# A change to a kernel

A Trainium2 kernel in Tile. Each change is traced through the code before it is run; then its result is given, and at the end why.

## The inputs

From the reference program:

~~~python
D_MODEL = 1024
BATCH = 1
SEQ = 128
DEPTH = 2
DEC_BATCH = 1
DEC_SEQ = 512
PAST_LEN = 128
GRID_W = 64
Q_BLOCK = 128
HA = 4
DA = 64
HB = 8
KVB = 2
DB = 64
HC = 8
DC = 64
NA_ROWS = 8
NA_COLS = 16
D_FF = 4 * D_MODEL
N_BRANCH = 3
ROPE_BASE = 10000.0
EPS = 1e-6
NEG = -1e30
QA = 2 * HA * DA
KA = 2 * HA * DA
VA = HA * 2 * DA
QB = HB * DB
KB = KVB * DB
VB = KVB * DB
QC = HC * DC
KC = HC * DC
VC = HC * DC
D_IN = QA + KA + VA + QB + KB + VB + QC + KC + VC + N_BRANCH * D_MODEL
SPLIT_IDX = (QA, QA + KA, QA + KA + VA, QA + KA + VA + QB, QA + KA + VA + QB + KB,
             QA + KA + VA + QB + KB + VB, QA + KA + VA + QB + KB + VB + QC,
             QA + KA + VA + QB + KB + VB + QC + KC, QA + KA + VA + QB + KB + VB + QC + KC + VC)
OUT_A = HA * 2 * DA
OUT_B = HB * DB
OUT_C = HC * DC
kernel_name = "hybrid_diffusion_parallel_mixer_step"
~~~

The reference program's inputs, by name, type and shape:

~~~text
x_prompt: float32 [1, 128, 1024]
x_sample: float32 [1, 512, 1024]
c: float32 [1, 1024]
cache_a_k: float32 [1, 2, 128, 8, 64]
cache_a_v: float32 [1, 2, 128, 4, 128]
cache_b_k: float32 [1, 2, 128, 2, 64]
cache_b_v: float32 [1, 2, 128, 2, 64]
cache_c_k: float32 [1, 2, 128, 8, 64]
cache_c_v: float32 [1, 2, 128, 8, 64]
c_ctx: float32 [1024]
w_mod: float32 [2, 1024, 6144]
b_mod: float32 [2, 6144]
g_norm1: float32 [2, 1024]
g_norm2: float32 [2, 1024]
w_in: float32 [2, 1024, 6912]
b_gate: float32 [2, 3072]
lambda_qk: float32 [2, 4, 64]
g_subln: float32 [2, 128]
g_qnorm: float32 [2, 64]
g_knorm: float32 [2, 64]
rel_bias: float32 [2, 8, 15, 31]
w_branch_a: float32 [2, 512, 1024]
w_branch_b: float32 [2, 512, 1024]
w_branch_c: float32 [2, 512, 1024]
w_out: float32 [2, 1024, 1024]
w_ff1: float32 [2, 1024, 4096]
w_ff2: float32 [2, 4096, 1024]
g_final: float32 [1024]
~~~

## The kernel

This version passes the check below. Parts that the changes do not touch are left out, as marked.

~~~python
import math
from contextlib import ExitStack
import numpy as np
import concourse.bacc as _bacc
import concourse.bass as bass
import concourse.tile as tile
from concourse import mybir
from concourse._compat import with_exitstack
F32 = mybir.dt.float32
F32R = mybir.dt.float32r
AF = mybir.ActivationFunctionType
ALU = mybir.AluOpType
AX = mybir.AxisListType
PSUM = bass.MemoryType.PSUM
DRAM = bass.MemoryType.DRAM
P = 128
DEPTH = 2
D = 1024
KT = 8
NLAT = 512
T = 640
NU = 10
UW = 384
EPS = 1e-6
NEG = -1e30
GW = 64
ROWS = 8
CW = 768
PW = 384
HALVES = ((0, 256), (256, 640))
MLP_GROUPS = (4, 4, 4, 4, 4, 4, 4, 2, 2)
EVAC = 300
SLACK = 0
FILL = 100
LAST = 2
LAM_INIT = [0.8 - 0.6 * math.exp(-0.3 * l) for l in range(DEPTH)]
def f32(ap):
    return ap.bitcast(F32)
def f32r(ap):
    return ap.bitcast(F32R)
class Plan:
    CELL = 16
    HOP = {
        "PE": {"PE": 0, "DVE": 196, "ACT": 197, "POOL": 224, "SP": 100, "X": 0},
        "DVE": {"PE": 256, "DVE": 134, "ACT": 198, "POOL": 155, "SP": 100, "X": 0},
        "ACT": {"PE": 271, "DVE": 142, "ACT": 145, "POOL": 150, "SP": 100, "X": 0},
        "POOL": {"PE": 150, "DVE": 68, "ACT": 75, "POOL": 96, "SP": 100, "X": 0},
        "X": {"PE": 0, "DVE": 0, "ACT": 0, "POOL": 0, "SP": 0, "X": 0},
        "SP": {"PE": 0, "DVE": 0, "ACT": 0, "POOL": 0, "SP": 0, "X": 0},
    }
    def __init__(self, nc):
        self.nc = nc
        self.ops = []
        self.writer = {}
        self.readers = {}
        self.bias = 0
        self.views = {}
    def view(self, pool, scratch, place, words):
        name = f"{place}_{len(self.views)}"
        ap = scratch.tile([P, words], F32, name=name)
        old = [v for v in self.views.values() if v["place"] == place]
        gate = None
        if old:
            gate = len(self.ops)
            self.ops.append(["X", 0.0, lambda R: None, set(old[-1]["used"]), 0, 0])
        self.views[ap.name] = {"place": place, "used": [], "gate": gate, "pool": pool, "words": words, "tile": None}
        return ap
    def real(self, ap):
        if not hasattr(ap, "ap"):
            return ap
        v = self.views.get(ap.name)
        if v is None:
            return ap
        if v["tile"] is None:
            v["tile"] = v["pool"].tile([P, v["words"]], F32, tag=v["place"], name=ap.name)
        r = bass.AP(v["tile"].tensor, ap.offset, ap.ap)
        return r if ap.dtype == F32 else r.bitcast(ap.dtype)
    def cells(self, ap):
# ... lines 79 to 97 left out
        where = ap.name if v is None else v["place"]
# ... lines 99 to 104 left out
        return [(where, q, x) for q in range(q0, q1 + 1) for x in cs]
    def add(self, eng, dur, fn, outs, ins, keys_out=(), keys_in=(), nbytes=0):
        i = len(self.ops)
        preds = set()
        rc, wc = list(keys_in), list(keys_out)
        for ap in list(ins) + list(outs):
            v = self.views.get(ap.name)
            if v is not None:
                v["used"].append(i)
                if v["gate"] is not None:
                    preds.add(v["gate"])
        for ap in ins:
            rc += self.cells(ap)
        for ap in outs:
            wc += self.cells(ap)
        for c in rc:
            w = self.writer.get(c)
            if w is not None:
                preds.add(w)
            self.readers.setdefault(c, []).append(i)
        for c in wc:
            w = self.writer.get(c)
            if w is not None:
                preds.add(w)
            r = self.readers.get(c)
            if r:
                preds.update(r)
                r.clear()
            self.writer[c] = i
        preds.discard(i)
        self.ops.append((eng, dur, fn, preds, nbytes, i + self.bias))
# ... lines 136 to 150 left out
        dma = 0.0
# ... lines 152 to 193 left out
    def issue(self):
        for i in self.schedule():
            self.ops[i][2](self.real)
    @staticmethod
    def free(ap):
        n = 1
        for _, c in ap.ap[1:]:
            n *= c
        return n
    def mm(self, out, lhsT, rhs, start, stop):
        n = self.free(rhs)
        if rhs.dtype == F32R:
            d = max(n, 256) / 2.4
        else:
            d = 4 * max(n, 128) / 2.4
        self.add("PE", d, lambda R: self.nc.tensor.matmul(R(out), R(lhsT), R(rhs), start=start, stop=stop), [out], [lhsT, rhs])
    def tp(self, out, in_, ident):
        self.add("PE", 55 if in_.dtype == F32R else 108, lambda R: self.nc.tensor.transpose(R(out), R(in_), ident), [out], [in_, ident])
    def act(self, out, in_, func, bias=0.0, scale=1.0, accum=None):
        d = (61 if in_.space == PSUM else 112) / 1.2 + self.free(out) / 1.2
        kw = {"bias": bias, "scale": scale}
        ins, outs = [in_], [out]
        for v in (bias, scale):
            if hasattr(v, "ap"):
                ins.append(v)
                d += 93
        if accum is not None:
            kw["accum_out"] = accum
            outs.append(accum)
            d += 93
        self.add("ACT", d, lambda R: self.nc.scalar.activation(R(out), R(in_), func, **kw), outs, ins)
    def vec(self, name, out, ins, *args, two=False, extra=(), n=None, **kw):
        n = n or max(self.free(out), max(self.free(x) for x in ins))
        d = (66 + n * (0.5 if two else 1.0)) / 0.96 + 61 * sum(hasattr(x, "ap") for x in args)
        self.add("DVE", d, lambda R: getattr(self.nc.vector, name)(R(out), *map(R, ins), *args, **kw), [out] + list(extra),
                 list(ins) + [x for x in args if hasattr(x, "ap")])
    def tt(self, out, a, b, op):
        self.vec("tensor_tensor", out, (a, b), op)
    def ts(self, out, a, s1, s2, op0, op1):
        two = a.space != PSUM and out.space != PSUM
        self.vec("tensor_scalar", out, (a,), s1, s2, op0, op1, two=two)
    def stt(self, out, a, s, b, op0, op1):
        n = self.free(out)
        d = (66 + n) / 0.96 + (61 if hasattr(s, "ap") else 0)
        self.add("DVE", d, lambda R: self.nc.vector.scalar_tensor_tensor(R(out), R(a), s, R(b), op0, op1), [out],
                 [a, b] + ([s] if hasattr(s, "ap") else []))
    def copy(self, out, a):
        self.vec("tensor_copy", out, (a,), two=a.space != PSUM)
    def red(self, out, a, axis, op, **kw):
        self.vec("tensor_reduce", out, (a,), axis, op, **kw)
    def recip(self, out, a):
        self.vec("reciprocal", out, (a,))
    def ttr(self, out, a, b, accum):
        d = (66 + self.free(out)) / 0.96
        self.add("DVE", d, lambda R: self.nc.vector.tensor_tensor_reduce(
            out=out, in0=R(a), in1=R(b), scale=1.0, scalar=0.0, op0=ALU.mult, op1=ALU.add, accum_out=accum), [out, accum], [a, b])
    def memset(self, out, v):
        self.add("POOL", 60 + self.free(out) / 1.4, lambda R: self.nc.gpsimd.memset(R(out), v), [out], [])
    def pts(self, out, a, s1, s2, op0, op1):
        d = 100 + self.free(out) * 0.913
        for s in (s1, s2):
            if hasattr(s, "ap"):
                d += 93
        self.add("POOL", d, lambda R: self.nc.gpsimd.tensor_scalar(R(out), R(a), s1, s2, op0, op1), [out],
                 [a] + [s for s in (s1, s2) if hasattr(s, "ap")])
    def ptt(self, out, a, b, op):
        n = self.free(out)
        d = 230 + 165 * n if op == ALU.pow else 100 + 2.3 * n
        self.add("POOL", d, lambda R: self.nc.gpsimd.tensor_tensor(R(out), R(a), R(b), op), [out], [a, b])
    def dma(self, out, in_, keys_out=(), keys_in=()):
        nb = 1
        for _, c in (out if out.space != DRAM else in_).ap:
            nb *= c
        self.add("SP", 60, lambda R: self.nc.sync.dma_start(R(out), R(in_)), [out], [in_], keys_out, keys_in, nbytes=4 * nb)
class Slots:
    def __init__(self, mem, base, width, n):
        self.mem, self.width = mem, width
        self.idle = [base + i * width for i in range(n)]
    def get(self, n=None):
        b = self.idle.pop(0)
        return b, self.mem[:, b:b + (n or self.width)]
    def put(self, b):
        self.idle.append(b)
class Ring:
    def __init__(self, mem, base, width, n):
        self.mem, self.base, self.width, self.n, self.i = mem, base, width, n, 0
    def get(self, n=None):
        b = self.base + (self.i % self.n) * self.width
        self.i += 1
        return self.mem[:, b:b + (n or self.width)]
class Pieces:
    def __init__(self, places):
        self.places = places
        self.idle = list(range(len(places)))
    def get(self):
        i = self.idle.pop(0)
        return i, self.places[i]
    def put(self, i):
        self.idle.append(i)
class Bump:
    def __init__(self, mem, base, top):
        self.mem, self.at, self.top = mem, base, top
    def take(self, n):
        b = self.at
        self.at += n
        assert self.at <= self.top, (self.at, self.top)
        return b
    def tile(self, n):
        b = self.take(n)
        return self.mem[:, b:b + n]
    def ring(self, width, n):
        return Ring(self.mem, self.take(width * n), width, n)
    def slots(self, width, n):
        return Slots(self.mem, self.take(width * n), width, n)
UNIT0, UNIT1A, UNIT1B = 7040, 3840, 2048
R_WORDS = 128 + 20 * PW + 16 * T + 2 * 768 + 10 * 512
F_WORDS = 53200 - R_WORDS - UNIT0 - UNIT1A - UNIT1B
@with_exitstack
def hybrid_step(ctx: ExitStack, tc: tile.TileContext, a: dict):
    nc = tc.nc
    pool = ctx.enter_context(tc.tile_pool(name="sb", bufs=1))
    ppool = ctx.enter_context(tc.tile_pool(name="ps", bufs=1, space=PSUM))
    dpool = ctx.enter_context(tc.tile_pool(name="dr", bufs=1, space=DRAM))
    mf = pool.tile([P, F_WORDS], F32, name="mf")
    mr = pool.tile([P, R_WORDS], F32R, name="mr")
    scratch_nc = _bacc.Bacc("TRN2", target_bir_lowering=False, num_devices=1)
    scratch = ctx.enter_context(tile.TileContext(scratch_nc))
    psm = ppool.tile([P, 8, 512], F32, name="psm")
    xspill = dpool.tile([KT, P, T], F32, name="xspill")
    ospill = dpool.tile([12, P, T], F32, name="ospill")
    pl = Plan(nc)
    def view(place, words):
        with scratch.tile_pool(name="names", bufs=1) as names:
            return pl.view(pool, names, place, words)
    hybrid_plan(pl, a, mf, mr, view, psm, xspill, ospill)
    with tc.manual_schedule():
        pl.issue()
    return pl
def hybrid_plan(pl, a, mf, mr, view, psm, xspill, ospill):
    mm, tp, act, tt, ts, stt = pl.mm, pl.tp, pl.act, pl.tt, pl.ts, pl.stt
    perf, perr = Bump(mf, 0, F_WORDS), Bump(mr, 0, R_WORDS)
    identf = perf.tile(P)
    identr = perr.tile(P)
    cosT = perf.tile(256).rearrange("p (t d) -> p t d", t=4)
    sinT = perf.tile(256).rearrange("p (t d) -> p t d", t=4)
    gqk = perf.tile(DEPTH * 128).rearrange("p (l s d) -> p l s d", l=DEPTH, s=2)
    bgate = perf.tile(48).rearrange("p (l d) -> p l d", l=DEPTH)
    bmod = perf.tile(96).rearrange("p (l d) -> p l d", l=DEPTH)
    gn = perf.tile(48)[:, :40].rearrange("p (n k) -> p n k", n=5)
    gsub = perf.tile(16)[:, :DEPTH]
    nlam = perf.tile(16)[:, :DEPTH]
    rmean = perf.tile(16)[:, :1]
    mhalf = perf.tile(16)
    ccol = perf.tile(16)
    mod = [perf.tile(96).rearrange("p (d i) -> p d i", i=2) for _ in range(DEPTH)]
    nA = [perf.tile(32).rearrange("p (n k i) -> p n k i", n=2, k=8) for _ in range(DEPTH)]
    small = perf.ring(16, 64)
# ... lines 351 to 353 left out
    hh = [perr.tile(T) for _ in range(KT)]
    hl = [perr.tile(T) for _ in range(KT)]
    hpairs = list(zip(hh, hl))
    rbase, fbase = perr.at, perf.at
    def fmem():
        return Bump(mf, fbase, F_WORDS)
    def rmem():
        return Bump(mr, rbase, R_WORDS)
    fb = fmem()
    xs = [fb.tile(T) for _ in range(KT)]
    accs, tmps = fb.ring(384, 2), fb.ring(384, 4)
    wms = fb.ring(D, 2)
    junk = psm[:, 6:8].rearrange("p b n -> p (b n)")
    def banks(*ids):
        return [psm[:, i] for i in ids]
    class Banks:
        def __init__(self, ids, w=1):
            self.ids, self.w, self.i = ids, w, 0
        def get(self):
            b = self.ids[self.i % len(self.ids)]
            self.i += 1
            return psm[:, b] if self.w == 1 else psm[:, b:b + self.w]
    class Stream:
        def __init__(self):
            self.n = a["w"].shape[0] * (CW // PW)
            self.made = 0
            self.pieces = {}
            self.raw = None
            self.pos = 0
            self.where = "PD"
        def make(self, upto):
            while self.made < min(upto, self.n):
                i = self.made
                j = i % (CW // PW)
                if j == 0:
                    self.raw = raws.get()
                    pl.dma(self.raw, a["w"][i // (CW // PW)])
                src = self.raw[:, j * PW:(j + 1) * PW]
                hi, lo = whis.get(), wlos.get()
                e = self.where
                if e[0] == "A":
                    act(hi, src, AF.Copy)
                else:
                    pl.pts(hi, src, 1.0, 0.0, ALU.mult, ALU.add)
                if e[1] == "P" or (e[1] == "M" and i % 2):
                    pl.ptt(lo, src, f32(hi), ALU.subtract)
                else:
                    tt(lo, src, f32(hi), ALU.subtract)
                self.pieces[i] = (hi, lo)
                self.made += 1
        def get(self, width, ahead=4):
            c = self.pos
            self.pos += width
            i, off = divmod(c, PW)
            self.make(i + 1 + ahead)
            hi, lo = self.pieces[i]
            return hi[:, off:off + width], lo[:, off:off + width]
    ws = Stream()
    pl.dma(identf, a["ident"])
    pl.dma(ccol, a["ccol"])
    for k in range(KT):
        pl.dma(xs[k], a["x"][k])
    pl.copy(identr, identf)
    pl.memset(rmean, 1.0 / D)
    pl.memset(mhalf, -0.5)
    u0 = view("U0", UNIT0)
    u1 = view("U1A", UNIT1A)
    b0 = Bump(u1, 0, UNIT1A)
    lqk = b0.tile(DEPTH * 256).rearrange("p (l s d) -> p l s d", l=DEPTH, s=4)
    lprod = b0.tile(DEPTH * 128).rearrange("p (l s d) -> p l s d", l=DEPTH, s=2)
    lsum = b0.tile(16)[:, :2 * DEPTH].rearrange("p (l s) -> p l s", l=DEPTH)
    def conditioning(m):
        scv = m[:, :2 * D].rearrange("p (i d) -> p i d", i=2)
        sct = junk
        for i in range(2):
            pl.dma(scv[:, i], a["cvec"][i].partition_broadcast(P))
            act(sct, scv[:, i], AF.Tanh, scale=0.5)
            stt(scv[:, i], sct, 1.0, scv[:, i], ALU.add, ALU.mult)
            ts(scv[:, i], scv[:, i], 0.5, 0.0, ALU.mult, ALU.add)
        return scv
    def finish(m, src, l, part):
        tt(m, src, bmod[:, l, part * 8:part * 8 + 8].unsqueeze(2).to_broadcast([P, 8, 2]), ALU.add)
        if part in (1, 4):
            w_ = part // 4
            stt(nA[l][:, w_], m, 1.0, gn[:, 2 * l + w_, :].unsqueeze(2).to_broadcast([P, 8, 2]), ALU.add, ALU.mult)
        if part == 2:
            ts(m, m, 0.5, 0.0, ALU.mult, ALU.add)
    def first_modulation(wm, row):
        sc = small.get()
        act(sc, ccol, AF.Tanh, scale=0.5)
        stt(ccol, sc, 1.0, ccol, ALU.add, ALU.mult)
        ts(ccol, ccol, 0.5, 0.0, ALU.mult, ALU.add)
        for k in range(KT):
            w = wm.get()
            pl.dma(w, a["wmod0"][k])
            for j in range(4):
                mm(psm[0:2, j], ccol[:, 2 * k:2 * k + 2], w[:, j * 512:(j + 1) * 512], k == 0, k == KT - 1)
        for j in (2, 3, 0, 1):
            dst = row[0:2, j * 512:(j + 1) * 512]
            if j % 2:
                act(dst, psm[0:2, j], AF.Copy)
            else:
                pl.copy(dst, psm[0:2, j])
        for part, b in ((1, 6), (0, 7)):
            for k in range(8):
                c = part * D + k * P
                tp(psm[:, b, 2 * k:2 * k + 2], row[0:2, c:c + P], identf[0:2, 0:2])
            finish(mod[0][:, part * 8:part * 8 + 8, :], psm[:, b, :16].rearrange("p (k i) -> p k i", i=2), 0, part)
    def modulation(wm, scv, l, parts):
        for part in parts:
            for k in range(8):
                b = part * 8 + k
                w = (wms if wm is None else wm).get()
                pl.dma(w, a["wmod"][l, b])
                for i in range(2):
                    pl.ttr(junk, w, scv[:, i], mod[l][:, b, i:i + 1])
                yield
            m = mod[l][:, part * 8:part * 8 + 8, :]
            finish(m, m, l, part)
    def run(gen, n=None):
        for _ in range(n or 1000):
            if next(gen, gen) is gen:
                break
    def lat_prompt(lo, hi):
        r = []
        if lo < NLAT:
            r.append((lo, min(hi, NLAT), 0))
        if hi > NLAT:
            r.append((max(lo, NLAT), hi, 1))
        return r
    class Norm:
        def __init__(self, half):
            self.c0, self.c1 = HALVES[half]
            self.w = self.c1 - self.c0
            self.n = 0
            self.acc, self.tmps = accs.get(self.w), tmps
            self.bank = psm[:, 4 + half]
        def add(self, xk):
            src = xk[:, self.c0:self.c1]
            if self.n == 0:
                act(self.acc, src, AF.Square)
            else:
                sq = self.tmps.get(self.w)
                act(sq, src, AF.Square)
                tt(self.acc, self.acc, sq, ALU.add)
            self.n += 1
        def rstd(self):
            n = self.w // P
            pb, R = self.bank[:, 400:400 + n], self.bank
            for i in range(n):
                mm(pb[:, i:i + 1], self.acc[:, i * P:(i + 1) * P], rmean, True, True)
            ms, rs = small.get(), small.get()
            ts(ms[:, :n], pb, 1.0, EPS, ALU.mult, ALU.add)
            pl.ptt(rs[:, :n], ms[:, :n], mhalf[:, :n], ALU.pow)
            for i in range(n):
                mm(R[:, i * P:(i + 1) * P], rs[:, i:i + 1].to_broadcast([P, P]), identf, True, True)
            return R
        def apply(self, A, m0, his, los):
            R = self.rstd()
            c0, c1 = self.c0, self.c1
            for k in range(KT):
                v = self.tmps.get(self.w)
                tt(v, R[:, :self.w], xs[k][:, c0:c1], ALU.mult)
                for d0, d1, i in lat_prompt(c0, c1):
                    u = v[:, d0 - c0:d1 - c0]
                    ts(u, u, A[:, k, i:i + 1], m0[:, k, i:i + 1], ALU.mult, ALU.add)
                act(his[k][:, c0:c1], v, AF.Copy)
                tt(los[k][:, c0:c1], v, f32(his[k][:, c0:c1]), ALU.subtract)
        def final(self):
            R = self.rstd()
            for k in range(KT):
                v = self.tmps.get(self.w)
                stt(v, xs[k][:, self.c0:self.c1], gn[:, 4, k:k + 1], R[:, :self.w], ALU.mult, ALU.mult)
                pl.dma(a["y"][k, :, self.c0:self.c1], v)
    def product(pb, rhs, halves=(0, 1), blocks=None, ahead=6):
        outs = [pb.get() for _ in halves]
        n = len(rhs)
        if blocks is None:
            blocks = []
        for k in range(n):
            if len(blocks) <= k:
                blocks.append(ws.get(P, ahead))
            wh, wl = blocks[k]
            rh, rl = rhs[k]
            for j, (w, r) in enumerate(((wh, rh), (wh, rl), (wl, rh))):
# ... lines 539 to 542 left out
    def kind(u):
        return "A" if u < 4 else ("B" if u < 6 else "C")
    zb, tz, sb1, tb_ = Banks((0, 1)), psm[:, 2], Banks((3, 4, 5)), Banks((6, 7))
    class Pairs:
        def __init__(self):
            self.i = 0
        def get(self):
            self.i += 1
            return (psm[:, 3:5], psm[:, 3:6:2], psm[:, 4:6])[(self.i - 1) % 3]
    sb2 = Pairs()
    class Phase1:
        def __init__(self):
            b, r = fmem(), rmem()
            self.hl = r.ring(768, 2)
            self.pt = r.slots(512, 10)
            self.pp = b.slots(T, 10)
            self.bias = b.tile(2048)
            self.ck, self.cv = b.tile(256), b.tile(128)
            self.zc = b.tile(UW)
            self.tmp = b.ring(320, 5)
            u0, u1a, u1b = [f32r(view(*x)) for x in (("U0", UNIT0), ("U1A", UNIT1A), ("U1B", UNIT1B))]
            self.q = [u0[:, :2560], u1a[:, :2560]]
            self.kk = [u0[:, 2560:3840], u1a[:, 2560:3840]]
            self.v = [u0[:, 3840:5376], u1b[:, :1536], u0[:, 5376:6912]]
            self.kp = [u1b[:, 1536:1792], u1b[:, 1792:2048]]
    class Unit:
        def __init__(self, l, u, ph):
            self.l, self.u, self.k, self.p = l, u, kind(u), ph
            q, kk, v, kp = ph.q[u % 2], ph.kk[u % 2], ph.v[u % 3], ph.kp[u % 2]
            self.kp = kp.rearrange("p (h k) -> p h k", h=2)
            self.qall = q.rearrange("p (f t) -> p f t", f=4)
            if self.k == "B":
                self.q = self.qall
                self.kk = kk.rearrange("p (h k) -> p h k", h=2)
                self.v = v[:, :6 * P].rearrange("p (c d) -> p c d", c=6)
            elif self.k == "A":
                self.q = q.rearrange("p (h s t) -> p h s t", h=2, s=2)
                self.kk = kk.rearrange("p (h k) -> p h k", h=2)
                self.v = v.rearrange("p (c s d) -> p c s d", c=6, s=2)
            else:
                self.q = q.rearrange("p (h s t) -> p h s t", h=2, s=2)
                self.kk = kk.rearrange("p (h k) -> p h k", h=2)
                self.v = v.rearrange("p (c h d) -> p c h d", c=6, h=2)
        def split(self, hi, lo, src):
            act(hi, src, AF.Copy)
            tt(lo, src, f32(hi), ALU.subtract)
        def cached(self):
            l, u, p = self.l, self.u, self.p
            ck = p.ck.rearrange("p (h k) -> p h k", h=2)
            cv = p.cv
            if self.k == "A":
                pl.dma(ck, a["cak"][l, u])
                pl.dma(cv, a["cav"][l, u])
                dst = self.kk[:, :, NLAT:]
                self.split(self.v[:, 4, 0], self.v[:, 4, 1], cv)
            elif self.k == "B":
                pl.dma(ck[:, 0], a["cbk"][l, u - 4])
                pl.dma(cv[:, :64], a["cbv"][l, u - 4])
                self.split(self.v[:, 4, :64], self.v[:, 4, 64:], cv[:, :64])
                self.split(self.kk[:, 0, NLAT:], self.kk[:, 1, NLAT:], ck[:, 0])
                return
            else:
                pl.dma(ck, a["cck"][l, u - 6])
                pl.dma(cv, a["ccv"][l, u - 6])
                c2 = cv.rearrange("p (h d) -> p h d", h=2)
                self.split(self.v[:, 4, :, :64], self.v[:, 4, :, 64:], c2)
                dst = self.kk[:, :, 2 * P:3 * P]
                self.bias = p.bias.rearrange("p (h j b k) -> p h j b k", h=2, j=4, b=2)
                pl.dma(self.bias, a["bias"][l, u - 6])
            act(dst, ck, AF.Copy)
            tt(dst[64:128], ck[64:128], f32(dst[64:128]), ALU.subtract)
        def project(self, W, t):
            zbank = zb.get()
            z = zbank[:, :UW]
            c = slice(t * P, (t + 1) * P)
            pl.bias = FILL
            for k in range(KT):
                wh, wl = W[k]
                mm(z, hh[k][:, c], wh, k == 0, False)
                mm(z, hh[k][:, c], wl, False, False)
                mm(z, hl[k][:, c], wh, False, k == KT - 1)
            pl.bias = -EVAC
            p, l, u = self.p, self.l, self.u
            prompt = t == 4
            nqk = 320 if self.k == "B" else 256
            nh = nqk // 64
            src = z
            if prompt:
                zc = p.zc
                if self.k == "B":
                    act(zc[:, 320:], z[:, 320:], AF.Copy)
                else:
                    act(zc, z, AF.Copy)
                src = zc
            if self.k == "B":
                sq = p.tmp.get()
                act(sq, z[:, :320], AF.Square)
                ssum = small.get()[:, :5]
                pl.red(ssum, sq.rearrange("p (h d) -> p h d", h=5), AX.X, ALU.add)
                pl.pts(ssum, ssum, 1.0 / 64, EPS, ALU.mult, ALU.add)
                pl.ptt(ssum, ssum, mhalf[:, :5], ALU.pow)
                zn = zc if prompt else p.tmp.get()
                for h in range(5):
                    stt(zn[:, h * 64:(h + 1) * 64], z[:, h * 64:(h + 1) * 64], ssum[:, h:h + 1], gqk[:, l, h // 4, :], ALU.mult, ALU.mult)
                src = zn
            vz = (zc if prompt else z)[:, (320 if self.k == "B" else 256):384]
# ... lines 649 to 654 left out
            else:
# ... lines 656 to 658 left out
                else:
                    for s0, d0, i in ((0, 64, t), (64, 0, (t + 1) % 4)):
                        s, d = slice(s0, s0 + 64), slice(d0, d0 + 64)
                        self.split(self.v[d, i, :, :64], self.v[d, i, :, 64:], vz[s])
            if prompt:
# ... lines 664 to 707 left out
            pl.bias = 0
        def scores(self, out, h, c, kcols, pr=False):
            kk = self.kp if pr else self.kk
            if self.k == "B":
                mm(out, self.q[:, h, c], kk[:, 0, kcols], True, False)
                mm(out, self.q[:, h, c], kk[:, 1, kcols], False, True)
            else:
                mm(out, self.q[:, h, 0, c], kk[:, h, kcols], True, False)
                mm(out, self.q[:, h, 1, c], kk[:, h, kcols], False, True)
        def split_T(self, tb, n=512):
            (bh, hi), (bl, lo) = self.p.pt.get(n), self.p.pt.get(n)
            self.split(hi, lo, tb[:, :n])
            return hi, lo, bh, bl
        def drop_T(self, e):
            self.p.pt.put(e[2])
            self.p.pt.put(e[3])
        def diff(self, P1, P2, sums):
            r = small.get()[:, :2]
            pl.recip(r, sums)
            tt(r[:, 1:2], r[:, 1:2], nlam[:, self.l:self.l + 1], ALU.mult)
            pl.pts(P1, P1, r[:, 0:1], 1.0, ALU.mult, ALU.mult)
            stt(P1, P2, r[:, 1:2], P1, ALU.mult, ALU.add)
        def dense_row(self, h, c, sums):
            sb = sb2.get()
            for hf in range(2):
                self.scores(sb[:, hf, :320], h, c, slice(hf * 320, (hf + 1) * 320))
            nm = small.get()[:, :1]
            pl.red(nm, sb[:, :, :320], AX.XY, ALU.max, negate=True)
            b, pt = self.p.pp.get()
            act(pt.rearrange("p (f k) -> p f k", f=2), sb[:, :, :320], AF.Exp, bias=nm, accum=sums)
            return b, pt
        def prompt_softmax(self, n, scale=True):
            sb = tb_.get()
            for m in range(n):
# ... lines 742 to 753 left out
        def prompt_T(self, pt, n):
            tb = tb_.get()
            for m in range(n):
                tp(tb[:, m * P:(m + 1) * P], pt[:, m * P:(m + 1) * P], identf)
            return self.split_T(tb, n * P)
        def out(self, i, x, c0, c1):
            pl.dma(ospill[i, :, c0:c1], x, keys_out=[("o", i, c0)])
        def jobs(self):
            if self.k == "A":
                return [self.job_A()]
            if self.k == "B":
                o = {}
                return [self.job_B(0, o), self.job_B_prompt()] + [self.job_B(m, o) for m in (1, 2, 3)]
            o = {}
            return [self.job_C(0, o), self.job_C_prompt(), self.job_C(1, o)]
        def chunks_T(self, rows):
            prs = []
            for ch in range(5):
                tb = tb_.get()
                for qt in range(4):
                    tp(tb[:, qt * P:(qt + 1) * P], rows[qt][1][:, ch * P:(ch + 1) * P], identf)
                prs.append(self.split_T(tb))
            for b, _ in rows:
                self.p.pp.put(b)
            return prs
        def job_A(self):
            p, l, u = self.p, self.l, self.u
            def pv(pairs, i):
                ob = tb_.get()[:, :256]
                n = len(pairs)
                for j, (ph, plo, vi) in enumerate(pairs):
                    vv = self.v[:, vi].rearrange("p s d -> p (s d)")
                    mm(ob, ph, vv, j == 0, False)
                    mm(ob, plo, vv, False, j == n - 1)
                act(on[:, i], ob[:, :P], AF.Copy)
                tt(on[:, i], ob[:, P:], on[:, i], ALU.add)
            D_ = []
# ... lines 791 to 829 left out
            p.pp.put(b)
        def fold(self, dst, ob):
            act(dst, ob[64:128], AF.Copy)
            tt(dst, ob[0:64], dst, ALU.add)
        def fold_head(self, o, i, half, ob):
            if i not in o:
                o[i] = self.p.pp.get(NLAT)
                self.fold(o[i][1][half * 64:half * 64 + 64], ob)
            else:
                b, x = o.pop(i)
                self.fold(x[half * 64:half * 64 + 64], ob)
                self.out(i, x, 0, NLAT)
                self.p.pp.put(b)
# ... lines 843 to 879 left out
        def job_C(self, h, o):
# ... lines 881 to 885 left out
            for qt in range(4):
# ... lines 887 to 897 left out
                pl.pts(pt, pt, s1, 1.0, ALU.mult, ALU.mult)
                rows.append((b, pt))
            yield
            prs = []
            for grp in ([(0, 0), (1, 1), (2, 2), (3, 1)], [(0, 1), (3, 2), (0, 2), (1, 2)], [(1, 0), (2, 0), (2, 1), (3, 0)]):
                tb = tb_.get()
                for i, (qt, th) in enumerate(grp):
                    tp(tb[:, i * P:(i + 1) * P], rows[qt][1][:, th * P:(th + 1) * P], identf)
                prs.append(self.split_T(tb))
            for b, _ in rows:
                p.pp.put(b)
            ob = tb_.get()
            o4 = ob.rearrange("p (q t) -> p q t", q=4)
            for s in range(2):
                mm(ob, self.v[:, 4, h], prs[0][s], s == 0, False)
            for ch, g, i0, qs in ((0, 1, 0, slice(0, 4, 3)), (1, 1, 256, slice(0, 2)), (2, 2, 0, slice(1, 3)), (3, 2, 256, slice(2, 4))):
                for s in range(2):
                    mm(o4[:, qs], self.v[:, ch, h], prs[g][s][:, i0:i0 + 256], False, ch == 3 and s == 1)
            for e in prs:
                self.drop_T(e)
            self.fold_head(o, 2 + self.u, h, ob)
            yield
        def job_C_prompt(self):
            p = self.p
            b, pt, _ = self.prompt_softmax(2)
            yield
            e = self.prompt_T(pt, 2)
            p.pp.put(b)
            ob = tb_.get()
            for m in range(2):
                c = slice(m * P, (m + 1) * P)
                mm(ob[:, c], self.v[:, 5, m], e[0][:, c], True, False)
                mm(ob[:, c], self.v[:, 5, m], e[1][:, c], False, True)
            self.drop_T(e)
            b, x = p.pp.get(P)
            for m in range(2):
                self.fold(x[m * 64:m * 64 + 64], ob[:, m * P:(m + 1) * P])
            self.out(2 + self.u, x, NLAT, T)
            p.pp.put(b)
            yield
    for t_, n_ in ((cosT, "cos"), (sinT, "sin"), (bgate, "bgate"), (bmod, "bmod"), (gn, "gn"), (gsub, "gsub"), (gqk, "gqk"), (lqk, "lqk")):
        pl.dma(t_, a[n_])
    norms = [Norm(hf) for hf in range(2)]
    for k in range(KT):
        for nm_ in norms:
            nm_.add(xs[k])
    first_modulation(Ring(u0, 0, 2 * D, 3), u1[:, UNIT1A - 2 * D:])
    ts(bgate, bgate, 0.5, 0.0, ALU.mult, ALU.add)
    tt(lprod, lqk[:, :, 0::2, :], lqk[:, :, 1::2, :], ALU.mult)
    pl.red(lsum, lprod, AX.X, ALU.add)
    act(lsum, lsum, AF.Exp)
    tt(nlam, lsum[:, :, 1], lsum[:, :, 0], ALU.subtract)
    for l in range(DEPTH):
        ts(nlam[:, l:l + 1], nlam[:, l:l + 1], 1.0, -LAM_INIT[l], ALU.mult, ALU.add)
    for nm_ in norms:
        nm_.apply(nA[0][:, 0], mod[0][:, 0:8], hh, hl)
    for l in range(DEPTH):
        last = l == DEPTH - 1
        ph = Phase1()
        ws.where = "AP"
        jobs = []
        def step(i):
            for j in (i - 2, i, i - 1):
                if 0 <= j < len(jobs):
                    next(jobs[j], None)
        n = 0
        for u in range(NU):
            un = Unit(l, u, ph)
            un.cached()
            W = [ws.get(UW, 1) for _ in range(KT)]
            for t in (0, 1, 4, 2, 3):
                un.project(W, t)
            for job in un.jobs():
                jobs.append(job)
                step(n)
                n += 1
        step(n)
        step(n + 1)
        ws.where = "PD"
        u0, u1 = view("U0", UNIT0), view("U1A", UNIT1A)
        gy = Pieces([u0[:, i * T:(i + 1) * T] for i in range(11)] + [u1[:, i * T:(i + 1) * T] for i in range(6)])
        oss = rmem().ring(T, 8)
        ub = view("U1B", UNIT1B)
        if l == 0:
            later = modulation(None, conditioning(ub), 0, (2, 3, 4, 5))
        else:
            later = iter(())
        pb = Banks((0, 1, 2, 3, 4, 5))
        ys = [None] * KT
        for b in range(3):
            og = []
            for i in range(4):
                bo, of = gy.get()
                pl.dma(of, ospill[4 * b + i], keys_in=[("o", 4 * b + i, 0), ("o", 4 * b + i, NLAT)])
                oh, ol = oss.get(), oss.get()
                pl.pts(oh, of, 1.0, 0.0, ALU.mult, ALU.add)
                tt(ol, of, f32(oh), ALU.subtract)
                gy.put(bo)
                og.append((oh, ol))
            gs = []
            for d in range(KT):
                outs = product(pb, hpairs)
                g = gy.get()
                for z, (c0, c1) in zip(outs, HALVES):
                    act(g[1][:, c0:c1], z[:, :c1 - c0], AF.Tanh, scale=0.5, bias=bgate[:, l, b * 8 + d:b * 8 + d + 1])
                gs.append(g)
                run(later, 1)
            if b == 2:
                for k in range(KT):
                    if l == 0:
                        pl.dma(xs[k], a["x"][k])
                    else:
                        pl.dma(xs[k], xspill[k], keys_in=[("x", k)])
# ... lines 1011 to 1027 left out
        norms = [Norm(hf) for hf in range(2)]
        def residual(d, hf, z, part):
            h0 = HALVES[hf][0]
            for c0, c1, i in lat_prompt(*HALVES[hf]):
                stt(xs[d][:, c0:c1], z[:, c0 - h0:c1 - h0], mod[l][:, part * 8 + d, i:i + 1], xs[d][:, c0:c1], ALU.mult, ALU.add)
        def staggered(pb, rhs, part, blks):
            for hf in range(2):
                for d in range(KT):
                    z, = product(pb, rhs, (hf,), blks[d], 3)
                    residual(d, hf, z, part)
                    norms[hf].add(xs[d])
# ... lines 1039 to 1042 left out
        for nm_ in norms:
            nm_.apply(nA[l][:, 1], mod[l][:, 24:32], hh, hl)
        u0, u1 = f32r(view("U0", UNIT0)), f32r(view("U1A", UNIT1A))
        rm = rmem()
        us_ = Pieces([u0[:, i * T:(i + 1) * T] for i in range(11)] + [u1[:, i * T:(i + 1) * T] for i in range(6)] + [rm.tile(T) for _ in range(10)])
# ... lines 1048 to 1066 left out
        def ff2(pb, us):
            for d in range(KT):
                if d % 3 == 0:
                    run(later, 1)
                for hf, z in enumerate(product(pb, [e[:2] for e in us])):
                    residual(d, hf, z, 5)
            for e in us:
                us_.put(e[2])
                us_.put(e[3])
# ... lines 1076 to 1082 left out
        norms = [Norm(hf) for hf in range(2)]
        staggered(Banks((0, 1, 2, 3)), [e[:2] for e in prevu], 5, [[] for _ in range(KT)])
        for nm_ in norms:
# ... lines 1086 to 1092 left out
def _perm():
    t = np.arange(NLAT)
    return (t % ROWS) * GW + t // ROWS
def _cat(order_blocks):
    return np.concatenate(order_blocks, axis=1)
def _kmajor(w, c0, c1):
    k = w.shape[0] // P
    return w[:, c0:c1].reshape(k, P, c1 - c0).transpose(1, 0, 2).reshape(P, -1)
def _unit_cols(u):
    r = np.arange
    if u < 4:
        return np.concatenate([u * 64 + r(64), (4 + u) * 64 + r(64), 512 + u * 64 + r(64), 512 + (4 + u) * 64 + r(64), 1024 + u * 128 + r(128)])
    if u < 6:
        v = u - 4
        return np.concatenate([1536 + v * 256 + r(256), 2048 + v * 64 + r(64), 2176 + v * 64 + r(64)])
    v = u - 6
    return np.concatenate([2304 + v * 128 + r(128), 2816 + v * 128 + r(128), 3328 + v * 128 + r(128)])
def _stream(i):
    parts = []
    for l in range(DEPTH):
        w_in = i["w_in"][l]
        for u in range(NU):
            parts.append(_kmajor(w_in[:, _unit_cols(u)], 0, UW))
        for b, n in enumerate(("w_branch_a", "w_branch_b", "w_branch_c")):
            for d in range(KT):
                c = 3840 + b * D + d * P
                parts.append(_kmajor(w_in, c, c + P))
            for d in range(KT):
                parts.append(_kmajor(i[n][l], d * P, (d + 1) * P))
        for k0, k1 in ((0, KT - LAST), (KT - LAST, KT)):
            for d in range(KT):
                parts.append(_kmajor(i["w_out"][l][k0 * P:k1 * P], d * P, (d + 1) * P))
        f0s = np.cumsum((0,) + MLP_GROUPS)
        def second(g):
            for d in range(KT):
                parts.append(_kmajor(i["w_ff2"][l][f0s[g] * P:f0s[g + 1] * P], d * P, (d + 1) * P))
        for g, n in enumerate(MLP_GROUPS):
            for f in range(f0s[g], f0s[g + 1]):
                parts.append(_kmajor(i["w_ff1"][l], f * P, (f + 1) * P))
            if g:
                second(g - 1)
        second(len(MLP_GROUPS) - 1)
    n = sum(p.shape[1] for p in parts)
    assert n % CW == 0
    w = np.empty((n // CW, P, CW), np.float32)
    flat = np.concatenate(parts, axis=1)
    w[:] = flat.reshape(P, n // CW, CW).transpose(1, 0, 2)
    return w
def _rope():
    t = np.arange(NLAT)
    col, row = t // ROWS, t % ROWS
    nf = 16
    inv = (np.float32(10000.0) ** (-np.arange(nf, dtype=np.float32) / np.float32(nf))).astype(np.float32)
    ar = (row.astype(np.float32)[:, None] * inv).astype(np.float64)
    ac = (col.astype(np.float32)[:, None] * inv).astype(np.float64)
    cos = np.concatenate([np.cos(ar), np.cos(ar), np.cos(ac), np.cos(ac)], 1)
    sin = np.concatenate([-np.sin(ar), np.sin(ar), -np.sin(ac), np.sin(ac)], 1)
    f = lambda z: np.ascontiguousarray(z.astype(np.float32).reshape(4, P, 64).transpose(1, 0, 2))
    return f(cos), f(sin)
def _bias(rel):
    L, H = rel.shape[:2]
    out = np.full((L, H, 4, P, 256), NEG, np.float32)
    for j in range(4):
# ... lines 1156 to 1161 left out
        c0 = np.clip(qc - 8, 0, GW - 16)
        ok = (k[None] >= 0) & (k[None] < NLAT) & (kc[None] >= c0[:, None]) & (kc[None] < c0[:, None] + 16)
        dr = kr[None] - qr[:, None] + 7
        dc = np.clip(kc[None] - qc[:, None] + 15, 0, 30)
        out[:, :, j] = np.where(ok, rel[:, :, dr, dc], np.float32(NEG))
    out = out.reshape(L, 4, 2, 4, P, 256).transpose(0, 1, 4, 2, 3, 5)
    return np.ascontiguousarray(out)
_OUTS = {"y": (KT, P, T), "newz": (DEPTH, NU, P, UW)}
def _layout(i):
    c = np.ascontiguousarray
    pm = _perm()
    x = np.concatenate([i["x_sample"][0][pm], i["x_prompt"][0]], 0)
    cos, sin = _rope()
    colmaj = lambda v: c(v.reshape(-1, P).T)
    a = {
        "x": c(x.T.reshape(KT, P, T)),
        "w": _stream(i),
        "wmod": c(i["w_mod"].transpose(0, 2, 1).reshape(DEPTH, 48, P, D)),
        "wmod0": c(i["w_mod"][0, :, :2 * D].reshape(KT, P, 2 * D)),
        "ccol": c(np.stack([i["c"][0], i["c_ctx"]], -1).reshape(KT, P, 2).transpose(1, 0, 2).reshape(P, 2 * KT)),
        "cvec": c(np.stack([i["c"][0], i["c_ctx"]])),
        "ident": np.eye(P, dtype=np.float32),
        "cos": cos, "sin": sin,
        "bgate": c(i["b_gate"].reshape(DEPTH, 24, P).transpose(2, 0, 1)),
        "bmod": c(i["b_mod"].reshape(DEPTH, 48, P).transpose(2, 0, 1)),
        "gn": c(np.stack([colmaj(v) for v in (i["g_norm1"][0], i["g_norm2"][0], i["g_norm1"][1], i["g_norm2"][1], i["g_final"])], 1)),
        "gsub": c(i["g_subln"].T),
        "gqk": c(np.broadcast_to(np.stack([i["g_qnorm"], i["g_knorm"]], 1)[None], (P, DEPTH, 2, 64))),
        "lqk": c(np.broadcast_to(i["lambda_qk"][None], (P, DEPTH, 4, 64))),
        "bias": _bias(i["rel_bias"]),
    }
    ak = i["cache_a_k"][0].transpose(0, 2, 3, 1)
    ak = np.stack([ak[:, 0:4], ak[:, 4:8]], 2)
    dup = lambda z: np.concatenate([z, z], -2)
# ... lines 1196 to 1198 left out
    a["cbv"] = c(i["cache_b_v"][0].transpose(0, 2, 1, 3))
    ck = dup(i["cache_c_k"][0].transpose(0, 2, 3, 1)).reshape(DEPTH, 4, 2, P, P)
    a["cck"] = c(ck.transpose(0, 1, 3, 2, 4))
    a["ccv"] = c(i["cache_c_v"][0].reshape(DEPTH, P, 4, P).transpose(0, 2, 1, 3))
    return a
def kernel(**inputs):
    from concourse.bass_utils import run_bass_kernel_spmd as _run
    arrays = _layout({n: np.asarray(v) for n, v in inputs.items()})
    nc = _bacc.Bacc("TRN2", target_bir_lowering=False, num_devices=1)
    aps = {}
    for n, v in arrays.items():
        aps[n] = nc.dram_tensor(n, v.shape, mybir.dt.from_np(v.dtype), kind="ExternalInput").ap()
    for n, s in _OUTS.items():
        aps[n] = nc.dram_tensor(n, s, F32, kind="ExternalOutput").ap()
# ... lines 1213 to 1215 left out
    c = np.ascontiguousarray
    y = r["y"].reshape(D, T).T
    ysam = np.empty((NLAT, D), np.float32)
    ysam[_perm()] = y[:NLAT]
# ... lines 1220 to 1228 left out
~~~

## The check

Each version is built for the chip and then run in the instruction-level simulator with its race detector on. The run must end, and the outputs must be finite and agree with the reference within bounds. A version can fail by a data race, a semaphore race, a deadlock, NaN or inf, wrong values, a read of memory that it has not written, or a refusal by the build. The simulator fills memory that was never written with NaN and refuses most reads of bytes that still belong to an earlier tile. Tile gives a tile its slot at its first write; tiles of one tag take their slots in the order in which the code first writes them, while other ready work may be reordered; a deadlock over slots is found when the kernel is built.

## Change 1, to the kernel above

~~~diff
--- before.py
+++ after.py
@@ -33,6 +33,7 @@
 SLACK = 0
 FILL = 100
 LAST = 2
+ORDER = (0, 1, 4, 2, 3)
 LAM_INIT = [0.8 - 0.6 * math.exp(-0.3 * l) for l in range(DEPTH)]
 def f32(ap):
     return ap.bitcast(F32)
@@ -246,7 +247,7 @@
     def ttr(self, out, a, b, accum):
         d = (66 + self.free(out)) / 0.96
         self.add("DVE", d, lambda R: self.nc.vector.tensor_tensor_reduce(
-            out=out, in0=R(a), in1=R(b), scale=1.0, scalar=0.0, op0=ALU.mult, op1=ALU.add, accum_out=accum), [out, accum], [a, b])
+            out=R(out), in0=R(a), in1=R(b), scale=1.0, scalar=0.0, op0=ALU.mult, op1=ALU.add, accum_out=accum), [out, accum], [a, b])
     def memset(self, out, v):
         self.add("POOL", 60 + self.free(out) / 1.4, lambda R: self.nc.gpsimd.memset(R(out), v), [out], [])
     def pts(self, out, a, s1, s2, op0, op1):
@@ -290,6 +291,12 @@
         return i, self.places[i]
     def put(self, i):
         self.idle.append(i)
+class Turns:
+    def __init__(self, places):
+        self.places, self.i = places, 0
+    def get(self):
+        self.i += 1
+        return self.places[(self.i - 1) % len(self.places)]
 class Bump:
     def __init__(self, mem, base, top):
         self.mem, self.at, self.top = mem, base, top
@@ -409,16 +416,19 @@
             hi, lo = self.pieces[i]
             return hi[:, off:off + width], lo[:, off:off + width]
     ws = Stream()
+    u0 = view("U0", UNIT0)
+    u1 = view("U1A", UNIT1A)
+    b0 = Bump(view("U1B", UNIT1B), 0, UNIT1B)
+    crow = b0.tile(D)[0:2]
     pl.dma(identf, a["ident"])
-    pl.dma(ccol, a["ccol"])
+    pl.dma(crow, a["cvec"])
+    for t_, n_ in ((ccol, "ccol"), (bmod, "bmod"), (gn, "gn")):
+        pl.dma(t_, a[n_])
     for k in range(KT):
         pl.dma(xs[k], a["x"][k])
     pl.copy(identr, identf)
     pl.memset(rmean, 1.0 / D)
     pl.memset(mhalf, -0.5)
-    u0 = view("U0", UNIT0)
-    u1 = view("U1A", UNIT1A)
-    b0 = Bump(u1, 0, UNIT1A)
     lqk = b0.tile(DEPTH * 256).rearrange("p (l s d) -> p l s d", l=DEPTH, s=4)
     lprod = b0.tile(DEPTH * 128).rearrange("p (l s d) -> p l s d", l=DEPTH, s=2)
     lsum = b0.tile(16)[:, :2 * DEPTH].rearrange("p (l s) -> p l s", l=DEPTH)
@@ -438,27 +448,51 @@
             stt(nA[l][:, w_], m, 1.0, gn[:, 2 * l + w_, :].unsqueeze(2).to_broadcast([P, 8, 2]), ALU.add, ALU.mult)
         if part == 2:
             ts(m, m, 0.5, 0.0, ALU.mult, ALU.add)
-    def first_modulation(wm, row):
-        sc = small.get()
-        act(sc, ccol, AF.Tanh, scale=0.5)
-        stt(ccol, sc, 1.0, ccol, ALU.add, ALU.mult)
-        ts(ccol, ccol, 0.5, 0.0, ALU.mult, ALU.add)
+    def silu(x, t):
+        act(t, x, AF.Tanh, scale=0.5)
+        stt(x, t, 1.0, x, ALU.add, ALU.mult)
+        ts(x, x, 0.5, 0.0, ALU.mult, ALU.add)
+    def first_norm(wm, m):
+        silu(ccol, small.get())
+        rows, junk = m.ring(P, 2), m.tile(D)
+        silu(crow, junk[0:2])
+        scv = m.tile(2 * D).rearrange("p (i d) -> p i d", i=2)
+        for i in range(2):
+            for j in range(2):
+                b = psm[:, 6 + j]
+                mm(b, identf[0:2, i:i + 1].to_broadcast([2, P]), crow[:, j * 512:(j + 1) * 512], True, True)
+                act(scv[:, i, j * 512:(j + 1) * 512], b, AF.Copy)
+        m4 = mod[0].rearrange("p (n k) i -> p n k i", n=6)
+        def load(k):
+            w, w2 = wm.get(), wm.get()
+            pl.dma(w, a["wmod0"][k])
+            pl.dma(w2, a["wmod"][0, k], keys_out=["begun"] if k == KT - 1 else [])
+            bank = psm[:, 6]
+            for j in range(KT):
+                mm(bank[0:2, :P], ccol[:, 2 * j:2 * j + 2], w[:, j * P:(j + 1) * P], j == 0, j == KT - 1)
+            for i in range(2):
+                pl.ttr(junk, w2, scv[:, i], m4[:, 0, k, i:i + 1])
+            row = rows.get()[0:2]
+            act(row, bank[0:2, :P], AF.Copy)
+            tp(bank[:, 256:258], row, identf[0:2, 0:2])
+            tt(m4[:, 1, k], bank[:, 256:258], bmod[:, 0, 8 + k:9 + k].to_broadcast([P, 2]), ALU.add)
+            ts(nA[0][:, 0, k], m4[:, 1, k], 1.0, gn[:, 0, k:k + 1], ALU.add, ALU.mult)
+            tt(m4[:, 0, k], m4[:, 0, k], bmod[:, 0, k:k + 1].to_broadcast([P, 2]), ALU.add)
+        load(0)
+        R = [nm_.rstd() for nm_ in norms]
         for k in range(KT):
-            w = wm.get()
-            pl.dma(w, a["wmod0"][k])
-            for j in range(4):
-                mm(psm[0:2, j], ccol[:, 2 * k:2 * k + 2], w[:, j * 512:(j + 1) * 512], k == 0, k == KT - 1)
-        for j in (2, 3, 0, 1):
-            dst = row[0:2, j * 512:(j + 1) * 512]
-            if j % 2:
-                act(dst, psm[0:2, j], AF.Copy)
-            else:
-                pl.copy(dst, psm[0:2, j])
-        for part, b in ((1, 6), (0, 7)):
-            for k in range(8):
-                c = part * D + k * P
-                tp(psm[:, b, 2 * k:2 * k + 2], row[0:2, c:c + P], identf[0:2, 0:2])
-            finish(mod[0][:, part * 8:part * 8 + 8, :], psm[:, b, :16].rearrange("p (k i) -> p k i", i=2), 0, part)
+            if k:
+                load(k)
+            for hf, (h0, h1) in enumerate(HALVES):
+                for d0, d1, i in lat_prompt(h0, h1):
+                    u = xs[k][:, d0:d1]
+                    stt(u, u, nA[0][:, 0, k, i:i + 1], R[hf][:, d0 - h0:d1 - h0], ALU.mult, ALU.mult)
+            for d0, d1, i in lat_prompt(0, T):
+                u = xs[k][:, d0:d1]
+                act(u, u, AF.Identity, bias=m4[:, 0, k, i:i + 1])
+            act(hh[k], xs[k], AF.Copy)
+            (tt if k == KT - 1 else pl.ptt)(hl[k], xs[k], f32(hh[k]), ALU.subtract)
+            yield k
     def modulation(wm, scv, l, parts):
         for part in parts:
             for k in range(8):
@@ -488,14 +522,14 @@
             self.n = 0
             self.acc, self.tmps = accs.get(self.w), tmps
             self.bank = psm[:, 4 + half]
-        def add(self, xk):
+        def add(self, xk, dve=True):
             src = xk[:, self.c0:self.c1]
             if self.n == 0:
                 act(self.acc, src, AF.Square)
             else:
                 sq = self.tmps.get(self.w)
                 act(sq, src, AF.Square)
-                tt(self.acc, self.acc, sq, ALU.add)
+                (tt if dve else pl.ptt)(self.acc, self.acc, sq, ALU.add)
             self.n += 1
         def rstd(self):
             n = self.w // P
@@ -608,19 +642,24 @@
                 self.split(self.v[:, 4, :, :64], self.v[:, 4, :, 64:], c2)
                 dst = self.kk[:, :, 2 * P:3 * P]
                 self.bias = p.bias.rearrange("p (h j b k) -> p h j b k", h=2, j=4, b=2)
-                pl.dma(self.bias, a["bias"][l, u - 6])
+                pl.dma(self.bias, a["bias"][l, u - 6], keys_in=["begun"])
             act(dst, ck, AF.Copy)
             tt(dst[64:128], ck[64:128], f32(dst[64:128]), ALU.subtract)
+        def summand(self, z, W, t, k):
+            c = slice(t * P, (t + 1) * P)
+            wh, wl = W[k]
+            mm(z, hh[k][:, c], wh, k == 0, False)
+            mm(z, hh[k][:, c], wl, False, False)
+            mm(z, hl[k][:, c], wh, False, k == KT - 1)
         def project(self, W, t):
-            zbank = zb.get()
-            z = zbank[:, :UW]
-            c = slice(t * P, (t + 1) * P)
+            z = zb.get()[:, :UW]
             pl.bias = FILL
             for k in range(KT):
-                wh, wl = W[k]
-                mm(z, hh[k][:, c], wh, k == 0, False)
-                mm(z, hh[k][:, c], wl, False, False)
-                mm(z, hl[k][:, c], wh, False, k == KT - 1)
+                self.summand(z, W, t, k)
+            pl.bias = 0
+            self.evacuate(z, t)
+        def evacuate(self, z, t):
+            c = slice(t * P, (t + 1) * P)
             pl.bias = -EVAC
             p, l, u = self.p, self.l, self.u
             prompt = t == 4
@@ -935,13 +974,21 @@
             self.out(2 + self.u, x, NLAT, T)
             p.pp.put(b)
             yield
-    for t_, n_ in ((cosT, "cos"), (sinT, "sin"), (bgate, "bgate"), (bmod, "bmod"), (gn, "gn"), (gsub, "gsub"), (gqk, "gqk"), (lqk, "lqk")):
-        pl.dma(t_, a[n_])
     norms = [Norm(hf) for hf in range(2)]
     for k in range(KT):
         for nm_ in norms:
-            nm_.add(xs[k])
-    first_modulation(Ring(u0, 0, 2 * D, 3), u1[:, UNIT1A - 2 * D:])
+            nm_.add(xs[k], nm_ is norms[1])
+    ws.where = "AP"
+    ws.make(2)
+    first = first_norm(Turns([u0[:, i * D:(i + 1) * D] for i in range(6)] + [wms.get(), wms.get()]), Bump(u1, 0, UNIT1A))
+    first_z = {t: psm[:, b, :UW] for t, b in zip(ORDER, (2, 0, 1, 3, 7))}
+    W = []
+    for k in first:
+        W.append(ws.get(UW, 1))
+        for t in ORDER:
+            Unit.summand(None, first_z[t], W, t, k)
+    for t_, n_ in ((cosT, "cos"), (sinT, "sin"), (bgate, "bgate"), (gsub, "gsub"), (gqk, "gqk"), (lqk, "lqk")):
+        pl.dma(t_, a[n_])
     ts(bgate, bgate, 0.5, 0.0, ALU.mult, ALU.add)
     tt(lprod, lqk[:, :, 0::2, :], lqk[:, :, 1::2, :], ALU.mult)
     pl.red(lsum, lprod, AX.X, ALU.add)
@@ -949,8 +996,6 @@
     tt(nlam, lsum[:, :, 1], lsum[:, :, 0], ALU.subtract)
     for l in range(DEPTH):
         ts(nlam[:, l:l + 1], nlam[:, l:l + 1], 1.0, -LAM_INIT[l], ALU.mult, ALU.add)
-    for nm_ in norms:
-        nm_.apply(nA[0][:, 0], mod[0][:, 0:8], hh, hl)
     for l in range(DEPTH):
         last = l == DEPTH - 1
         ph = Phase1()
@@ -964,9 +1009,13 @@
         for u in range(NU):
             un = Unit(l, u, ph)
             un.cached()
-            W = [ws.get(UW, 1) for _ in range(KT)]
-            for t in (0, 1, 4, 2, 3):
-                un.project(W, t)
+            if l == 0 and u == 0:
+                for t in ORDER:
+                    un.evacuate(first_z[t], t)
+            else:
+                W = [ws.get(UW, 1) for _ in range(KT)]
+                for t in ORDER:
+                    un.project(W, t)
             for job in un.jobs():
                 jobs.append(job)
                 step(n)
@@ -1177,7 +1226,7 @@
         "x": c(x.T.reshape(KT, P, T)),
         "w": _stream(i),
         "wmod": c(i["w_mod"].transpose(0, 2, 1).reshape(DEPTH, 48, P, D)),
-        "wmod0": c(i["w_mod"][0, :, :2 * D].reshape(KT, P, 2 * D)),
+        "wmod0": c(i["w_mod"][0, :, D:2 * D].reshape(KT, P, KT, P).transpose(2, 1, 0, 3).reshape(KT, P, D)),
         "ccol": c(np.stack([i["c"][0], i["c_ctx"]], -1).reshape(KT, P, 2).transpose(1, 0, 2).reshape(P, 2 * KT)),
         "cvec": c(np.stack([i["c"][0], i["c_ctx"]])),
         "ident": np.eye(P, dtype=np.float32),
~~~

### Trace

1. The hunks, in order.
- `ORDER = (0, 1, 4, 2, 3)`: names the token-tile order.
- `ttr`: `out=R(out)` instead of `out=out`.
- `Turns`: a cyclic list of places.
- Setup: views U0, U1A and U1B are taken early; `b0` moves from U1A to U1B and holds `crow`. `ccol`, `bmod` and `gn` load first.
- `first_modulation` gives way to the generator `first_norm`: PSUM banks 6 and 7, U0 and wms for weights, U1A for scratch, `xs` in place, then `hh`/`hl`.
- `Norm.add`: a Pool option. `project`: split into `summand`, `project` and `evacuate`; the name `zbank` goes.
- `bias` DMA: waits for the key "begun".
- Main flow: five z groups in banks 2, 0, 1, 3, 7 are fed while `first_norm` runs; unit 0 of layer 0 only evacuates. `apply` for layer 0 goes.
- `wmod0`: new layout.

2. View sizes. U1A holds `m.ring(P, 2)` = 256, `m.tile(D)` = 1024 and scv 2048: 3328 of 3840. U1B holds 1024 + 512 + 256 + 16 = 1808 of 2048. U0 serves six places of 1024: 6144 of 7040. wms gives two more, so `Turns` has eight places and 16 gets. At k=4 `w` returns to place 0; the write is ordered after the k=0 matmuls through `readers`. All fit.

3. Do view names reach the instructions as real tiles? `junk` and `scv` in `first_norm` are views, so `out=R(out)` is now needed, and `in1=R(b)` was there. `R` returns a PSUM AP unchanged, so `modulation`, which still uses the outer `junk` in psm, is unaffected. `accum` is `m4[:, 0, k, i:i+1]`, on `mf`. Unwrapped scalars (`nA`, `gn`, `m4` as bias) lie on `mf`, and `tp`'s unwrapped ident is `identf`. No view escapes unwrapped.

4. View handover. `Phase1()` takes the next U0, U1A, U1B views and its gate is `set(old[-1]["used"])` at that point. Every use of `crow`, `lqk`, `lprod`, `scv`, `rows` and the U0 weights is added before the layer loop. The gate holds them all; no late use of the old tile follows.

5. Values of the broadcast. `identf[0:2, i:i+1].to_broadcast([2, P])` is 1 on partition i and 0 on the other. The product with `crow[:, ...]`, K=2, gives row i of `crow` on all 128 partitions, 512 columns, one bank. `crow` is written by its DMA and by `silu` before; `junk[0:2]` is written by the Tanh before `stt` reads it. Both operands start at partition 0.

6. The new layout. `[j, p, k, m]` transposed by (2, 1, 0, 3) gives `w[p, j*P+m] = w_mod[j*P+p, D+k*P+m]`. The matmul pairs it with `ccol[:, 2*j:2*j+2]`, summed over j=0..7, and yields scale block k as [2, 128]. The transpose gives [128, 2], plus `bmod[:, 0, 8+k]`. `ts(..., 1.0, gn, ADD, MULT)` forms (1+scale)·g, as `finish` did for part 1. The shift comes from `wmod[0, k]`, block k of part 0, by `ttr` along D against scv, then `bmod[:, 0, k]`. Both equal the old quantities; blocks 0, 4 and 7 follow the same indices.

7. Normalisation. `lat_prompt(0,256)` gives (0,256,0); (256,640) gives (256,512,0) and (512,640,1). `stt` multiplies x by nA and by R from bank 4 or 5, one PSUM input. `act(Identity, bias)` adds the shift over (0,512,0) and (512,640,1). The order matches x·R·A + m0. `ptt` on Pool touches only SBUF (`hl`, `xs`, `hh`), and likewise `acc` and `sq`; the Trainium skill's PSUM page bars only PSUM from that engine. Does overwriting `xs` lose the residual? At b == 2 with l == 0, `pl.dma(xs[k], a["x"][k])` reloads it.

8. PSUM banks. Open groups: t=0 in 2, t=1 in 0, t=4 in 1, t=2 in 3, t=3 in 7; R in 4 and 5; `load` in 6. No two accumulations share a bank, except that bank 7 first carries the j=1 broadcast, whose ACT reads precede the first `summand` in program order and overlap its columns. `summand` starts at k == 0 and stops at k == 7. `W` has k+1 entries when `W[k]` is read.

9. Bank 6: can the transpose of block k fall into the open group of block k+1? They use columns 256:258 and :128. The skill's PSUM page says a first matmul clears the bits of the whole bank in its quadrants, so a transpose between two of the eight matmuls could lose a partial sum. The deciding lines in `cells` and `schedule` are left out. Printed evidence: `job_C_prompt` opens `ob[:, c]` for m=0 and m=1 in one bank, each with a hi matmul and a later lo one, where lo becomes ready after hi. Column-only ordering would let m=1's start slip between m=0's two. This version passes, which points to `cells` ordering PSUM more coarsely than columns. Besides, the transpose has the lower index. The suspicion is weakened, not fully closed.

10. Evacuation. `tz = psm[:, 2]` is the transpose bank and t=0 sits there too. ORDER evacuates t=0 first, so the other tiles' transposes into bank 2 come after it. For t=0 itself, all reads of z must precede its own transposes in program order; those lines of `project` are left out. The split of `vz[s]` for the C units is printed before them. Bank 7 must not be written before t=3 is evacuated; `tb_` is seen only in jobs, added after all evacuations. Unseen lines could also use `zbank`; `c` was recreated in `evacuate`, and no printed line after the split uses `zbank`.

11. Stream. `ws.make(2)` then eight `ws.get(UW, 1)`: width 384 = PW, so one piece each, the same sequence as unit 0 had. Unit 1 continues at piece 8. Stream order is unchanged. "begun" is written by the k=7 DMA, planned well before the first `bias` DMA of unit 6, so it cannot form a cycle.

12. Early loads: `bmod` and `gn` before `load(0)`; `rmean` and `mhalf` before `rstd`; `norms` is bound before the generator first runs. `lqk` is loaded before `lprod`. No read precedes its write.

13. Forecast. No certain fault was found. The riskiest new access is the shared use of bank 6 by group and transpose, supported by the ordering that `job_C_prompt` already needs; next is the t=0 group in the bank of `tz`, met by evacuating it first. A pass is expected, with wrong values the likeliest alternative.

Verdict before the run: it passes the check (chance of passing: 80 in 100).

### Result

The version passed the check.

## Why change 1 passed

A near version deadlocked:

~~~text
DeadlockException: Deadlock detected!
Tile U1A_1_63 (needed by I-211, InstCustomDveAnt from kernel.py::249) is waiting for a slot of internal tag 'U1A_1_names_61'.
  line 1252, in kernel: with tile.TileContext(nc) as tc:
~~~

From that version to this one (the hunks that bear on the fault; 10 others are left out):

~~~diff
--- before.py
+++ after.py
@@ -248,5 +248,5 @@
         d = (66 + self.free(out)) / 0.96
         self.add("DVE", d, lambda R: self.nc.vector.tensor_tensor_reduce(
-            out=out, in0=R(a), in1=R(b), scale=1.0, scalar=0.0, op0=ALU.mult, op1=ALU.add, accum_out=accum), [out, accum], [a, b])
+            out=R(out), in0=R(a), in1=R(b), scale=1.0, scalar=0.0, op0=ALU.mult, op1=ALU.add, accum_out=accum), [out, accum], [a, b])
     def memset(self, out, v):
         self.add("POOL", 60 + self.free(out) / 1.4, lambda R: self.nc.gpsimd.memset(R(out), v), [out], [])
~~~

The easiest place to break is `ttr` in `first_norm`. There `junk`, the `m.tile(D)` of `rows, junk = m.ring(P, 2), m.tile(D)`, comes from the U1A view, an AP made in the `scratch` context by `view`, inside the short-lived pool "names". Only `real` maps such an AP to a tile of the kernel's own pool, so every view operand must pass through `R`. This version writes `out=R(out)`, and `scv` passes through `in1=R(b)`.

The near version kept `out=out`. Its message names `U1A_1_63`, needed by I-211, an `InstCustomDveAnt` from `kernel.py::249`, waiting on tag `U1A_1_names_61`. Both the view name and the pool "names" are in that tag: the instruction wrote the scratch tile, not the kernel's U1A tile. The hunk printed above changes exactly this operand; that the tile belongs to the `scratch` context and not to the kernel's own is likely why no slot came, since the builder's code is not printed.

In the passing kernel before the change, the same `out=out` was safe because the only `junk` was `psm[:, 6:8]`, which is no view and which `real` returns unchanged. The rule comes from the code (`real`) and the message. The accumulator output needs no mapping: `m4` lies on `mf`.

The trace in hindsight. The forecast was right. Step 3 decided it: it saw that `junk` is a view, that `out=R(out)` "is now needed", and that PSUM operands pass unchanged. The sums of step 2 hold: 3328, 1808, 6144 and 16 gets.

Step 8 is false in "No two accumulations share a bank, except that bank 7": bank 6 too takes the j=0 broadcasts and then eight `load` groups, and banks 4 and 5 each hold the mean columns and then R. Step 7's "The order matches x·R·A + m0" is false as to order: the new `stt` multiplies by `nA` before R, where `apply` multiplied by R first; the two agree but for rounding.

Step 9 rested on left-out `cells` and `schedule` lines and an inference from `job_C_prompt`; step 10 rested on left-out `project` lines. The pass settles both for the simulator's schedule, not for the chip. The trace named no definite second fault.

To carry over. When a kernel records operations on placeholder APs and maps them at issue, check that every placeholder operand of each recorded call goes through the mapping once a buffer moves from a fixed tile to a placeholder, scratch outputs included.
